# A change to a kernel

A Trainium2 kernel in raw Bass. Each change is traced through the code before it is run; then its result is given, and at the end why.

## The inputs

From the reference program:

~~~python
D_MODEL = 1024
BATCH = 1
SEQ = 256
DEPTH = 1
DEC_BATCH = 8
DEC_SEQ = 4
PAST_LEN = 256
PAGE_SIZE = 128
HEAD_DIM = 64
DSA_GROUPS = ((128, 1), (512, 4), (2048, 16))
DSA_HEADS = 4
DSA_BLOCK = 128
MOBA_HEADS = 4
MOBA_BLOCK = 256
MOBA_TOPK = 3
MOBA_Q_CHUNK = 64
ROT_DIM = HEAD_DIM // 4
ROPE_THETA = 500000.0
D_FF = -(-8 * D_MODEL // (3 * 256)) * 256
N_DSA_GROUPS = len(DSA_GROUPS)
DSA_WIDTH = N_DSA_GROUPS * DSA_HEADS * HEAD_DIM
DSA_OUT = DSA_HEADS * HEAD_DIM
MOBA_WIDTH = MOBA_HEADS * HEAD_DIM
W_IN_SPLITS = [DSA_WIDTH, 2 * DSA_WIDTH, 3 * DSA_WIDTH, 3 * DSA_WIDTH + MOBA_WIDTH,
               3 * DSA_WIDTH + 2 * MOBA_WIDTH, 3 * DSA_WIDTH + 3 * MOBA_WIDTH,
               3 * DSA_WIDTH + 3 * MOBA_WIDTH + D_MODEL]
W_IN_COLS = 3 * DSA_WIDTH + 3 * MOBA_WIDTH + 2 * D_MODEL
LN_EPS = 1e-5
ALPHA = (2 * DEPTH) ** 0.25
BETA = (8 * DEPTH) ** -0.25
kernel_name = "dilated_moba_gated_deepnorm_decoder_step"
_drawn_inputs = setup_inputs
def setup_inputs(seed: int = 0) -> dict:
    key = jax.random.key(seed)
    ks = jax.random.split(key, 24)
    f32 = jnp.float32
    nrm = lambda k, shape, s: jax.random.normal(k, shape, f32) * s
    n_pages = PAST_LEN // PAGE_SIZE
    n_used = DEC_BATCH * n_pages
    n_phys = n_used + max(1, n_used // 4)
    page_table = jax.random.permutation(ks[0], n_phys)[:n_used].reshape(DEC_BATCH, n_pages).astype(jnp.int32)
    lw = [min(w, PAST_LEN) for w, _ in DSA_GROUPS]
    return {
        'x_prompt': nrm(ks[1], (BATCH, SEQ, D_MODEL), 1.0),
        'x_sample': nrm(ks[2], (DEC_BATCH, DEC_SEQ, D_MODEL), 1.0),
        'cache_kv_a0': nrm(ks[3], (DEPTH, DEC_BATCH, lw[0], 2, DSA_HEADS, HEAD_DIM), 1.0),
        'cache_kv_a1': nrm(ks[4], (DEPTH, DEC_BATCH, lw[1], 2, DSA_HEADS, HEAD_DIM), 1.0),
        'cache_kv_a2': nrm(ks[5], (DEPTH, DEC_BATCH, lw[2], 2, DSA_HEADS, HEAD_DIM), 1.0),
        'cache_kv_b': nrm(ks[6], (DEPTH, n_phys, PAGE_SIZE, 2, MOBA_HEADS, HEAD_DIM), 1.0),
        'page_table': page_table,
        'c_prompt': nrm(ks[7], (BATCH, D_MODEL), 1.0),
        'c_sample': nrm(ks[8], (DEC_BATCH, D_MODEL), 1.0),
        'w_ada': nrm(ks[9], (DEPTH, D_MODEL, 6 * D_MODEL), 0.5 * D_MODEL ** -0.5),
        'b_ada': nrm(ks[10], (DEPTH, 6 * D_MODEL), 0.02),
        'w_in': nrm(ks[11], (DEPTH, D_MODEL, W_IN_COLS), D_MODEL ** -0.5),
        'w_pa': nrm(ks[12], (DEPTH, DSA_OUT, D_MODEL), DSA_OUT ** -0.5),
        'w_pb': nrm(ks[13], (DEPTH, MOBA_WIDTH, D_MODEL), MOBA_WIDTH ** -0.5),
        'w_o': nrm(ks[14], (DEPTH, D_MODEL, D_MODEL), BETA * D_MODEL ** -0.5),
        'ln1_g': 1.0 + nrm(ks[15], (DEPTH, D_MODEL), 0.02),
        'ln1_b': nrm(ks[16], (DEPTH, D_MODEL), 0.02),
        'w_up': nrm(ks[17], (DEPTH, D_MODEL, 2 * D_FF), D_MODEL ** -0.5),
        'w_down': nrm(ks[18], (DEPTH, D_FF, D_MODEL), BETA * D_FF ** -0.5),
        'ln2_g': 1.0 + nrm(ks[19], (DEPTH, D_MODEL), 0.02),
        'ln2_b': nrm(ks[20], (DEPTH, D_MODEL), 0.02),
    }
def setup_inputs(seed=0):
    import zlib
    import numpy as np
    out = dict(_drawn_inputs(seed))
    spreads = {}
    factors = {'cache_kv_b': 6.395, 'ln1_g': 7.707, 'ln1_b': 7.771, 'ln2_g': 8.014, 'ln2_b': 8.339}
    for name, (base, spread) in spreads.items():
        noise = np.random.default_rng([zlib.crc32(name.encode()), seed]).standard_normal(out[name].shape)
        drawn = base * np.exp(spread * noise) if base else spread * noise
        out[name] = __import__('jax').numpy.asarray(drawn.astype(out[name].dtype))
    for name, factor in factors.items():
        out[name] = (out[name] * factor).astype(out[name].dtype)
    return out
~~~

## The kernel

This version passes the check below. Parts that the changes do not touch are left out, as marked.

~~~python
import math
from contextlib import ExitStack
import concourse.bass as bass
from concourse import mybir
from concourse.alu_op_type import AluOpType as ALU
F32 = mybir.dt.float32
F32R = mybir.dt.float32r
ACT = mybir.ActivationFunctionType
D = 1024
KT = D // 128
PROMPT = 256
DEC_B, DEC_T = 8, 4
SAMPLE = DEC_B * DEC_T
TOK = PROMPT + SAMPLE
PAST = 256
PAGE = 128
N_PAGES = PAST // PAGE
# ... lines 18 to 20 left out
D_FF = -(-8 * D // (3 * 256)) * 256
# ... lines 22 to 27 left out
SCALE = E ** -0.5
NEG = -1.0e30
RAW = 3
SPLIT = 4
N_ADA0 = 8
MIX0 = N_ADA0
GATE0 = MIX0 + 24
ADA1 = GATE0 + 8
# ... lines 36 to 67 left out
    b, _, t = row_of(np.arange(128))
# ... lines 69 to 82 left out
C_ID, C_ONE, C_COS, C_SIN = 0, 128, 256, 256 + TOK
C_MS = 256 + 2 * TOK
# ... lines 85 to 88 left out
C_EPS = C_MB0 + 128
C_SELM = C_EPS + 1
C_SEL = C_SELM + 8
C_END = C_SEL + SAMPLE
# ... lines 93 to 110 left out
NEW_COL = [128, 416, 512, 800]
# ... lines 112 to 121 left out
        self.sem, self.n = sem, 0
# ... lines 123 to 136 left out
    return sum(len(heads) for _, _, heads in UNITS[:u])
def keys_of(u):
    br, t, _ = UNITS[u]
# ... lines 140 to 142 left out
def build(nc, x_prompt, x_sample, cache_a, cache_rows, cache_b, page_table, c_prompt, c_sample, w_ada, b_ada, w_in,
# ... lines 144 to 148 left out
    def sb(name, shape, dt=F32, offset=None):
        size = 4
        for n in shape[1:]:
            size *= n
        if offset is None:
            offset = at[0]
            at[0] += (size + 31) // 32 * 32
        return nc.alloc_sbuf_tensor_at(name, list(shape), dt, offset=offset), offset
    xT, _ = sb("xT", [128, KT, TOK])
    act_hi, _ = sb("act_hi", [128, KT, TOK], F32R)
    act_lo, _ = sb("act_lo", [128, KT, TOK], F32R)
    raw, _ = sb("raw", [128, RAW, 2048])
    w_hi, _ = sb("w_hi", [128, SPLIT, 1024], F32R)
    w_lo, _ = sb("w_lo", [128, SPLIT, 1024], F32R)
    cst, _ = sb("cst", [128, C_END])
    qkvg, o_qkvg = sb("qkvg", [128, 32, TOK])
    kvin, _ = sb("kvin", [128, 2, 6, 256])
# ... lines 166 to 168 left out
    tmp, o_tmp = sb("tmp", [128, 3840])
    o_tokens, _ = sb("o_tokens", [128, 2, 2, 256])
    mod, _ = sb("mod", [128, 48, 9])
    rowbuf, _ = sb("rowbuf", [18, 3, 256])
    mod_t, _ = sb("mod_t", [128, 8, 9])
    c_hl, _ = sb("c_hl", [128, KT, 18], F32R)
    small, _ = sb("small", [128, 128])
    rows, _ = sb("rows", [64, 128])
    pages, _ = sb("pages", [1, DEC_B * N_PAGES], mybir.dt.int32)
    x_tok, _ = sb("x_tok", [128, 3, D], F32, o_tok)
    s_msk, _ = sb("s_msk", [128, 832], F32, o_tmp)
    s_prb, _ = sb("s_prb", [128, 832], F32, o_tmp + 832 * 4)
    s_prbT, _ = sb("s_prbT", [128, 10, 128], F32, o_qz)
    msk, _ = sb("msk", [128, 768], F32, o_tmp)
    prb, _ = sb("prb", [128, 2, 768], F32, o_tmp + 768 * 4)
    prbT, _ = sb("prbT", [128, 2, 768], F32, o_tmp + 3 * 768 * 4)
    oT_hi, _ = sb("oT_hi", [128, 4, TOK], F32R, o_kT)
    oT_lo, _ = sb("oT_lo", [128, 4, TOK], F32R, o_qz)
    assert 4 * TOK <= 2 * 832 and 4 * TOK <= 4 * 2 * 4 * 48
    f_hi, _ = sb("f_hi", [128, FT, TOK], F32R, o_qkvg)
    f_lo, _ = sb("f_lo", [128, FT, TOK], F32R, o_qkvg + FT * TOK * 4)
    assert o_qkvg + 2 * FT * TOK * 4 <= o_tok
    ln_rows, _ = sb("ln_rows", [128, 2, D], F32, o_tok)
    y_tok, _ = sb("y_tok", [128, 3, D], F32, o_tok + 2 * D * 4)
    silu_t, _ = sb("silu_t", [128, 2, TOK], F32, o_tmp)
# ... lines 194 to 200 stand in the diff
    shift, _ = sb("shift", [128, TOK], F32, o_tmp)
    off_mean, _ = sb("off_mean", [128, TOK], F32, o_tmp + TOK * 4)
    off_sq, _ = sb("off_sq", [128, TOK], F32, o_tmp + 2 * TOK * 4)
    h2_t, _ = sb("h2_t", [128, KT, TOK], F32, o_qkvg + 16 * TOK * 4)
    rope_t, _ = sb("rope_t", [128, 2, TOK], F32, o_tmp)
    ctok, _ = sb("ctok", [9, D], F32, o_tmp)
    c_t, _ = sb("c_t", [128, KT, 9], F32, o_tmp + 8 * TOK * 4)
    lnp, _ = sb("lnp", [128, 80])
    st6, _ = sb("st6", [128, 3, 4, 6])
    ident = cst[:, C_ID:C_ID + 128]
    ones = cst[:, C_ONE:C_ONE + 128]
    assert at[0] <= nc.sbuf_usable_end
    psum = nc.alloc_psum_tensor("psum", [128, 8, 512], F32)
    def sem(name):
        return nc.alloc_semaphore(name)
    const_in, x_in, c_in, rows_in, pages_in = sem("const_in"), sem("x_in"), sem("c_in"), sem("rows_in"), sem("pages_in")
    ln_rows_in = sem("ln_rows_in")
    raw_in = [sem(f"raw_in{i}") for i in range(RAW)]
    kv_in = [sem(f"kv_in{i}") for i in range(KV_PLACES)]
    tables_in, moved, masked_s, sel_done, ln1_ready = (sem(n) for n in ("tables_in", "moved", "masked_s", "sel_done", "ln1_ready"))
    stored, y_stored = sem("stored"), sem("y_stored")
    hi_ready, lo_ready, half_used = sem("hi_ready"), sem("lo_ready"), sem("half_used")
    acc_free = [sem("acc_free0"), sem("acc_free1")]
# ... lines 224 to 227 left out
    ada_done, ada_row, ada_turned, ada_mod = sem("ada_done"), sem("ada_row"), sem("ada_turned"), sem("ada_mod")
# ... lines 229 to 245 left out
        "sums_done", "off_ready", "var_ready", "std_ready", "rstd_ready"))
    centred = sem("centred")
    centred_s, h2s_ready, pool_step, x1_scaled = (sem(n) for n in ("centred_s", "h2s_ready", "pool_step", "x1_scaled"))
# ... lines 249 to 254 stand in the diff
    sp_past, pe_past, dve_past = sem("sp_past"), sem("pe_past"), sem("dve_past")
    def halves_of(n):
        if isinstance(n, int) and n >= DOWN0:
# ... lines 258 to 260 left out
    def raw_need(n, slot):
        extra = sum(1 for m in (PAB0, PAB0 + 1) if m % RAW == slot and n >= m)
        return 16 * (n // RAW + 1 + extra)
    MIX_TRIPS = 4
    UP_PAIRS = 3
    UP_TRIPS = PAIRS // UP_PAIRS
    w_in_v = w_in.rearrange("(k p) n -> p k n", p=128)
    w_ada_v = w_ada.rearrange("(k p) n -> p k n", p=128)
# ... lines 269 to 273 left out
    def raw8(slot):
        return raw[:, slot, :].rearrange("p (k n) -> p k n", k=8)
    def raw_half(n_static_slot, hh, by_rows):
        if by_rows:
            return raw[:, n_static_slot, 1024 * hh:1024 * hh + 1024]
        return raw8(n_static_slot)[:, :, 128 * hh:128 * hh + 128]
    def kv_place(b, kind):
        if kind == 0:
            return b % 4, b // 4
        place = (0, 1, 4)[b % 3]
# ... lines 284 to 290 stand in the diff
        return t[:, slot, :].rearrange("p (k n) -> p k n", k=8)
    def split_hi(act, nb, slot4, rslot, hh, need, by_rows=False):
        act.wait_ge(raw_in[rslot], need)
        if not isinstance(nb, int) or nb >= SPLIT:
            act.wait_ge(half_used, nb - SPLIT + 1)
        nc.scalar.activation(part(w_hi, slot4, by_rows), raw_half(rslot, hh, by_rows), ACT.Copy).then_inc(hi_ready, 1)
    def split_lo(dve, nb, slot4, rslot, hh, by_rows=False):
        dve.wait_ge(hi_ready, nb + 1)
        nc.vector.tensor_tensor(part(w_lo, slot4, by_rows), raw_half(rslot, hh, by_rows),
                                part(w_hi, slot4, by_rows).bitcast(F32), ALU.subtract).then_inc(lo_ready, 1)
    def halves(first, last):
        out = []
        for n in range(first, last):
            by_rows = PAB0 <= n < WO0 or n >= DOWN0
            for hh in range(1 if n >= DOWN0 and (n - DOWN0) % 6 == 5 else 2):
                nb = halves_of(n) + hh
                out.append((nb, nb % SPLIT, n % RAW, hh, by_rows, raw_need(n, n % RAW)))
# ... lines 308 to 310 left out
    def hi_static(act, nb):
        if nb in ALL:
            _, s, r, hh, by, need = ALL[nb]
            split_hi(act, nb, s, r, hh, need, by)
    def lo_static(dve, nb):
        if nb in ALL:
            _, s, r, hh, by, need = ALL[nb]
            split_lo(dve, nb, s, r, hh, by)
# ... lines 319 to 323 left out
    AHEAD = SPLIT
    block = ctx.enter_context(nc.Block())
    @block.sync
    def _(sp):
# ... lines 328 to 354 stand in the diff
            sp.dma_start(dst[:, 1:3, :], cache_a[1][b, :, kind, :].rearrange("(n p) c -> p n c", p=128)).then_inc(s, 16)
            src = cache_a[2][b, :, kind, :].rearrange("(g r) c -> g r c", r=16)[:, 0:4, :]
            sp.dma_start(dst[0:64, 5, :], src).then_inc(s, 16)
            for j in range(N_PAGES):
                page = sp.value_load(pages[0:1, N_PAGES * b + j:N_PAGES * b + j + 1], min_val=0, max_val=cache_b.shape[0] - 1)
                sp.dma_start(dst[:, 3 + j, :], cache_b[bass.ds(page, 1), :, kind, :].rearrange("a p c -> (a p) c")).then_inc(s, 16)
        def load_static(n):
            if n < ADA1:
                col = 3072 + 256 * (n - GATE0)
                load(n, n % RAW, w_in_v[:, :, col:col + 256], raw8(n % RAW), False)
            elif n < PAB0:
                j = 20 + n - ADA1
                load(n, n % RAW, w_ada_v[:, :, 256 * j:256 * j + 256], raw8(n % RAW), False)
            elif n < WO0:
                j = n - PAB0
                dst = raw[:, n % RAW, :].rearrange("p (k n) -> p k n", k=4)
                load(n, n % RAW, w_pa_v[:, :, 512 * j:512 * j + 512], dst[:, 0:2, :], False)
                sp.dma_start(dst[:, 2:4, :], w_pb_v[:, :, 512 * j:512 * j + 512]).then_inc(raw_in[n % RAW], 16)
            elif n < ADA2:
                j = n - WO0
                load(n, n % RAW, w_o_v[:, :, 256 * j:256 * j + 256], raw8(n % RAW), False)
            else:
# ... lines 377 to 394 stand in the diff
        load_static(GATE0 + 6)
        for b in range(3, DEC_B):
            sp.wait_ge(pv_s, b - 2)
            load_kv(b, 1)
            load_static(GATE0 + 4 + b)
        for n in range(GATE0 + 4 + DEC_B, UP0):
            load_static(n)
        with sp.Fori(0, UP_TRIPS) as i:
            for k in range(6):
                n = UP0 + k
                col = sp.snap((i * 3 + k // 2) * 256 + (D_FF if k % 2 == 0 else 0))
                sp.wait_ge(lo_ready, i * 12 + 2 * (n - RAW + 1))
                sp.sem_inc(sp_past, 1)
                sp.dma_start(raw8(n % RAW), w_up_v[:, :, bass.ds(col, 256)]).then_inc(raw_in[n % RAW], 16)
        for n in range(UP0 + 6 * UP_TRIPS, DOWN0):
            k = n - UP0
            col = (k // 2) * 256 + (D_FF if k % 2 == 0 else 0)
            load(n, n % RAW, w_up_v[:, :, col:col + 256], raw8(n % RAW), False)
        for n in range(DOWN0, DOWN0 + 12):
            c, hcol = (n - DOWN0) % 6, (n - DOWN0) // 6
            nk = min(4, FT - 4 * c)
            dst = raw[:, n % RAW, 0:512 * nk].rearrange("p (k n) -> p k n", k=nk)
            load(n, n % RAW, w_down_v[:, 4 * c:4 * c + nk, 512 * hcol:512 * hcol + 512], dst, False)
# ... lines 418 to 426 left out
        sp.wait_ge(moved, 16 * 3 * DEC_B)
# ... lines 428 to 431 left out
    def unit_mm(pe, nb, slot, bank, rhs_ready=None, before=0):
# ... lines 433 to 447 left out
    def ada_turn(pe, a, bank, slot):
        pe.wait_ge(ada_row, a + 1)
        pe.sem_inc(pe_past, 1)
        for hh in range(2):
            mm = nc.tensor.transpose(psum[:, bank, 256 + 18 * hh:256 + 18 * hh + 18],
                                     rowbuf[:, slot, 128 * hh:128 * hh + 128], cst[0:18, 0:18])
        mm.then_inc(ada_turned, 1)
# ... lines 455 to 457 left out
    def _(pe):
# ... lines 459 to 463 left out
        pe.wait_ge(rows_in, 48)
        nc.tensor.transpose(psum[:, 1, 0:64], rows[:, :], cst[0:64, 0:64]).then_inc(turned_rows, 1)
        def turn_x():
# ... lines 467 to 473 left out
            for k in range(KT):
                mm = nc.tensor.transpose(psum[:, 0, SAMPLE * k:SAMPLE * k + SAMPLE],
                                         x_tok[0:SAMPLE, 2, 128 * k:128 * k + 128], cst[0:SAMPLE, 0:SAMPLE])
            mm.then_inc(turned_x, 1)
        pe.wait_ge(c_ready, 1)
        for a in range(N_ADA0):
            if a >= 3:
                pe.wait_ge(ada_mod, a - 2)
            for hh in range(2):
                ada_mm(pe, 2 * a + hh, (2 * a + hh) % SPLIT, 5 + a % 3, hh)
            if a >= 1:
                ada_turn(pe, a - 1, 5 + (a - 1) % 3, (a - 1) % 3)
# ... lines 486 to 488 left out
        ada_turn(pe, N_ADA0 - 1, 5 + (N_ADA0 - 1) % 3, (N_ADA0 - 1) % 3)
        def mix(i, first=False):
            for k in range(6):
                nb0 = i * 12 + 2 * (MIX0 + k)
                for hh in range(2):
                    slot = (2 * k + hh) % SPLIT
                    if k % 2 == 0:
                        u = i * 6 + (k + hh)
                        if not (first and k == 0):
                            pe.wait_ge(acc_free[hh], i * 3 + k // 2)
                        unit_mm(pe, nb0 + hh, slot, hh, h_lo if first and k == 0 and hh == 0 else None)
                    else:
                        a = i * 3 + (N_ADA0 + k // 2)
                        bank = (N_ADA0 + k // 2) % 3
# ... lines 503 to 519 stand in the diff
                        pe.wait_ge(v_tok, j - 1)
                else:
                    pe.wait_ge(roped, k_blk(g, hp) + 1 if g < 3 else 15 + hp)
                    if j >= 2:
                        pe.wait_ge(k_tok, j - 1)
                blk = (v_blk if kind == 0 else k_blk)(g, hp)
# ... lines 526 to 531 stand in the diff
        def keys_turn(idx):
            b, hp = idx // 2, idx % 2
            if hp == 0:
                place, before = kv_place(b, 0)
                pe.wait_ge(kv_in[place], 16 * KV_LOADS * (before + 1))
# ... lines 537 to 539 left out
            for n, (tile, nr, _) in enumerate(kv_pieces()):
                bank = 4 + 2 * hp + (n >= 3)
                col = 128 * n if n < 3 else (0, 64, 192)[n - 3]
                mm = nc.tensor.transpose(psum[:, bank, col:col + nr], kv_tile(b, 0)[0:nr, tile, 128 * hp:128 * hp + 128],
                                         cst[0:nr, 0:nr])
            mm.then_inc(kt_turned, 1)
        def sample_scores(idx):
# ... lines 547 to 550 left out
            for g, (c0, n, bank, o0) in enumerate(((0, 160, 2, 0), (160, 288, 2, 160), (448, 96, 3, 0), (544, 288, 3, 96))):
                w = qz[:, g, hp, b % 4, 16 * half:16 * half + 32]
                mm = nc.tensor.matmul(psum[r0:r0 + 32, bank, o0:o0 + n], w, kT[:, hp, c0:c0 + n],
# ... lines 554 to 556 left out
        for idx in range(2 * DEC_B + 1):
            if idx < 2 * DEC_B:
# ... lines 559 to 568 left out
        def sample_values(b):
# ... lines 570 to 577 left out
            place, before = kv_place(b, 1)
            pe.wait_ge(kv_in[place], 16 * KV_LOADS * (before + 1))
# ... lines 580 to 631 left out
        for s in range(16):
            u = 24 + s
            pe.wait_ge(acc_free[s % 2], u // 2)
# ... lines 635 to 667 left out
        for h in range(4):
# ... lines 669 to 675 left out
            for m in range(4):
                n = 4 * h + m
                if n < 2:
                    pe.wait_ge(acc_free[n], 20)
# ... lines 680 to 711 left out
        pe.wait_ge(ada_mod, 22)
# ... lines 713 to 715 left out
        def up_pair(j, first=False):
# ... lines 717 to 743 left out
        def down_mm(hcol, kk, m):
# ... lines 745 to 752 left out
            elif kk == FT - 2:
                mm.then_inc(down_done, 1)
        for hcol in range(2):
            for kk in range(0, FT if hcol == 0 else FT - 6, 2):
                pe.wait_ge(lo_ready, 2 * DOWN0 + 11 * hcol + kk // 2 + 1)
                if hcol == 0:
                    pe.wait_ge(f_lo_ready, kk + 2)
                if hcol == 0 and kk == 0:
                    pe.wait_ge(f_ready, 2 * PAIRS)
                if hcol == 1 and kk == 0:
                    pe.wait_ge(ada_mod, 24)
                for m in range(4):
                    down_mm(hcol, kk, m)
                if hcol == 1 and kk == 4:
# ... lines 767 to 769 left out
        for m in range(4):
            for kk in range(FT - 6, FT, 2):
                down_mm(1, kk, m)
# ... lines 773 to 776 left out
    def _(act):
# ... lines 778 to 781 left out
        for nb in range(AHEAD):
            hi_static(act, nb)
        def ada_rows(a, bank, slot, used):
# ... lines 785 to 792 stand in the diff
                    act.wait_ge(turned_x, j + 1)
                    nc.scalar.activation(xT[:, 4 * j:4 * j + 4, 0:128], psum[:, 1 + j, :].rearrange("p (k c) -> p k c", c=128),
                                         ACT.Copy).then_inc(x_ready_act, 1)
# ... lines 796 to 802 stand in the diff
                    nb = nb0 + hh
                    if k % 2 == 0 and kinds[k // 2]:
                        act.wait_ge(half_used, nb + 1)
                        blk = i * 6 + (k + hh)
                        nc.scalar.activation(block_at(qkvg, blk), psum[:, hh, 0:TOK], ACT.Copy).then_inc(evicted, 1)
                    elif k % 2 == 1 and hh == 1:
                        a8 = N_ADA0 + k // 2
# ... lines 810 to 827 stand in the diff
            if idx >= 2:
                act.wait_ge(scored_s, idx - 1)
            nc.scalar.activation(kT[:, hp, 0:128], psum[:, 4 + 2 * hp, 0:128], ACT.Copy)
            nc.scalar.activation(kT[:, hp, 160:416], psum[:, 4 + 2 * hp, 128:384], ACT.Copy).then_inc(kt_x, 1)
        for br, (c0, c1) in enumerate(((0, 544), (544, 832))):
            act.wait_ge(max_s, br + 1)
            nc.scalar.activation(s_prb[:, c0:c1], s_msk[:, c0:c1], ACT.Exp, bias=small[:, 4 + br:5 + br], scale=SCALE,
                                 accum_out=small[:, 6 + br:7 + br]).then_inc(exp_s, 1)
        def softmax_exp(u):
# ... lines 837 to 840 left out
            for i in range(len(UNITS[u][2])):
                r, n = rows_before(u) + i, keys_of(u)
                act.wait_ge(maxed, r + 1)
                nc.scalar.activation(prb[:, u % 2, i * n:i * n + n], msk[:, i * n:i * n + n], ACT.Exp,
                                     bias=small[:, 16 + r:17 + r], scale=SCALE, accum_out=small[:, 32 + r:33 + r]).then_inc(exped, 1)
# ... lines 846 to 853 left out
        for s in range(16):
            if s >= 14:
                act.wait_ge(acc_free[s % 2], (24 + s) // 2)
            act.wait_ge(half_used, 2 * GATE0 + s + 1)
            if s == 8:
                act.wait_ge(tok_turned, 16)
            nc.scalar.activation(qkvg[:, gate_slot(s), :], psum[:, s % 2, 0:TOK], ACT.Copy).then_inc(acc_free[s % 2], 1)
            hi_static(act, 2 * GATE0 + s + AHEAD)
# ... lines 862 to 879 left out
            nc.scalar.activation(oT_hi[:, 2 * br:2 * br + 2, 0:PROMPT], psum[:, 3 - br, :].rearrange("p (k c) -> p k c", c=PROMPT),
                                 ACT.Copy).then_inc(oT_h, 1)
        oT_leading(0)
# ... lines 883 to 899 stand in the diff
            if h % 2 == 1:
                for m in range(2 * h - 2, 2 * h + 2):
# ... lines 902 to 906 left out
        for m in range(KT):
            hi_static(act, 2 * WO0 + m + AHEAD)
# ... lines 909 to 921 left out
        hi_static(act, 2 * ADA2 + AHEAD)
        nc.scalar.activation(small[:, 70:71], cst[:, C_EPS:C_EPS + 1], ACT.Sqrt)
# ... lines 924 to 927 left out
        nc.scalar.activation(rstd[:], off_sq[:], ACT.Sqrt, bias=cst[:, C_EPS:C_EPS + 1]).then_inc(std_ready, 1)
        hi_static(act, 2 * ADA2 + 1 + AHEAD)
        ada_rows(22, 7, 22 % 3, 2 * ADA2 + 2)
        ada_rows(23, 5, 23 % 3, 2 * ADA2 + 4)
        for m in range(KT):
            act.wait_ge(h2_ready, m + 1)
            nc.scalar.activation(act_hi[:, m, 0:PROMPT], h2_t[:, m, 0:PROMPT], ACT.Identity,
                                 bias=mod[:, 24 + m, 0:1]).then_inc(h2_hi, 1)
# ... lines 936 to 957 left out
        for j in range(3):
            up_pair(j, j, 0)
            if j == 1:
                act.wait_ge(x1_scaled, 1)
                for m in range(KT):
                    nc.scalar.activation(xT[:, m, :], xT[:, m, :], ACT.Identity, bias=lnp[:, 72 + m:73 + m],
                                         scale=lnp[:, 64 + m:65 + m]).then_inc(x1_ready, 1)
# ... lines 965 to 969 left out
        for nb in range(2 * DOWN0, LAST + 1):
            hi_static(act, nb + AHEAD)
# ... lines 972 to 976 left out
        nc.scalar.activation(small[:, 70:71], cst[:, C_EPS:C_EPS + 1], ACT.Sqrt)
        for t in range(3):
            nt = 128 if t < 2 else SAMPLE
            act.wait_ge(var2, t + 1)
            nc.scalar.activation(small[0:nt, 60 + t:61 + t], small[0:nt, 51 + 2 * t:52 + 2 * t], ACT.Sqrt,
                                 bias=cst[0:nt, C_EPS:C_EPS + 1]).then_inc(std2, 1)
            if t < 2:
                act.wait_ge(rs2, t + 1)
                nc.scalar.activation(y_tok[:, t, 0:512], y_tok[:, t, 0:512], ACT.Identity,
                                     bias=small[:, 66 + t:67 + t], scale=small[:, 63 + t:64 + t]).then_inc(y_norm, 1)
    @block.vector
    def _(dve):
        V = nc.vector
        def link(ins):
            dve_link.up(ins)
            dve.wait_ge(dve_link.sem, dve_link.n)
# ... lines 993 to 995 left out
        V.tensor_copy(lnp[:, 0:64], psum[:, 1, 0:64]).then_inc(rows_ready, 1)
        for nb in range(AHEAD):
# ... lines 998 to 1003 stand in the diff
            src = psum[:, bank, 256:292].rearrange("p (k h c) -> p k c h", k=2, h=2)
            V.tensor_reduce(dst, src, mybir.AxisListType.X, ALU.add).then_inc(ada_mod, 1)
        def add_bias(b0, b1, a_done):
            dve.wait_ge(ada_mod, a_done)
            link(V.tensor_tensor(mod[:, b0:b1, :], mod[:, b0:b1, :],
                                 lnp[:, b0:b1].unsqueeze(2).broadcast_to([128, b1 - b0, 9]), ALU.add))
        def modulate_samples(dst, src, sh, sc):
            by_b = lambda i: mod[:, 8 * i:8 * i + 8, 1:9].unsqueeze(3).broadcast_to([128, KT, DEC_B, DEC_T])
            d4 = dst[:, :, PROMPT:TOK].rearrange("p k (b t) -> p k b t", t=DEC_T)
            s4 = src[:, :, PROMPT:TOK].rearrange("p k (b t) -> p k b t", t=DEC_T)
            link(V.tensor_tensor(d4, s4, by_b(sc), ALU.mult))
            link(V.tensor_tensor(d4, d4, by_b(sh), ALU.add))
        def modulate_prompt(dst, src, m, sh, sc, done):
            V.tensor_scalar(dst[:, m, 0:PROMPT], src[:, m, 0:PROMPT], mod[:, 8 * sc + m, 0:1], mod[:, 8 * sh + m, 0:1],
                            ALU.mult, ALU.add).then_inc(done, 1)
        def rest_of(src, m, leading, done):
# ... lines 1020 to 1030 stand in the diff
                                  psum[:, 3 + j, :].rearrange("p (k c) -> p k c", c=128)).then_inc(x_ready_dve, 1)
# ... lines 1032 to 1039 stand in the diff
        for k in range(KT + 1):
            if k < KT:
# ... lines 1042 to 1047 stand in the diff
            V.stream_shuffle(rope_t[:, hh, :], psum[:, hh, 0:TOK], SWAP).then_inc(acc_free[hh], 1)
            dve.wait_ge(acc_free[hh], turn + 1)
            V.tensor_tensor(rope_t[:, hh, :], rope_t[:, hh, :], cst[:, C_SIN:C_SIN + TOK], ALU.mult).then_inc(sin_done, 1)
        def rope_last(blk, ru, hh):
# ... lines 1052 to 1058 stand in the diff
                    if k % 2 == 0 and kinds[k // 2]:
                        rope_first(rope_base + k + hh, hh, i * 3 + k // 2)
# ... lines 1061 to 1088 stand in the diff
            for hp in range(2):
                for h2 in range(2):
                    dst = qz[E * h2:E * h2 + E, g, hp, :, :].rearrange("p q (s c) -> p q s c", c=16)
                    dst = dst[:, :, 0:3:2, 8 * hp + 4 * h2:8 * hp + 4 * h2 + 4]
                    src = qkvg[E * h2:E * h2 + E, q_blk(g, hp), PROMPT:TOK].rearrange("p (s q t) -> p q s t", s=2, t=4)
                    V.tensor_copy(dst, src)
                last = V.tensor_copy(kT[:, hp, NEW_COL[g]:NEW_COL[g] + SAMPLE], qkvg[:, k_blk(g, hp), PROMPT:TOK])
# ... lines 1096 to 1104 stand in the diff
            if idx >= 2:
                dve.wait_ge(scored_s, idx - 1)
            V.tensor_copy(kT[:, hp, 448:512], psum[:, 5 + 2 * hp, 0:64])
            V.tensor_copy(kT[:, hp, 544:800], psum[:, 5 + 2 * hp, 64:320]).then_inc(kt_y, 1)
        dve.wait_ge(scored_s, 2 * DEC_B)
        for j, (c0, c1, bank, o0) in enumerate(((0, 448, 2, 0), (448, 544, 3, 0), (544, 832, 3, 96))):
            ins = V.tensor_tensor_reduce(s_msk[:, c0:c1], psum[:, bank, o0:o0 + c1 - c0], cst[:, C_MS + c0:C_MS + c1],
                                         1.0, -3.0e38, ALU.add, ALU.max, small[:, j:j + 1])
            link(ins)
        link(V.tensor_tensor(small[:, 1:2], small[:, 0:1], small[:, 1:2], ALU.max))
        V.tensor_scalar(small[:, 4:5], small[:, 1:2], -SCALE, None, ALU.mult).then_inc(max_s, 1)
        V.tensor_scalar(small[:, 5:6], small[:, 2:3], -SCALE, None, ALU.mult).then_inc(max_s, 1)
        def softmax_max(u):
# ... lines 1118 to 1124 left out
            for i in range(len(heads)):
                r = rows_before(u) + i
                src = psum[:, 2:4, :].rearrange("p b c -> p (b c)")[:, 512 * i:512 * i + n]
                link(V.tensor_tensor_reduce(msk[:, i * n:i * n + n], src, cst[:, m0:m0 + n], 1.0, -3.0e38, ALU.add, ALU.max,
                                            small[:, 112 + r:113 + r]))
                V.tensor_scalar(small[:, 16 + r:17 + r], small[:, 112 + r:113 + r], -SCALE, None, ALU.mult).then_inc(maxed, 1)
# ... lines 1131 to 1147 left out
        def own_rows(half):
# ... lines 1149 to 1152 left out
            for br in range(2):
                ins = V.tensor_tensor(o_masked[:, half, 256 * br:256 * br + 256].rearrange("p (j e) -> p j e", e=E),
# ... lines 1155 to 1160 left out
        for s in range(16):
            lo_static(dve, 2 * GATE0 + s + AHEAD)
            if s == 1:
                dve.wait_ge(exp_s, 2)
                link(V.reciprocal(small[:, 10:12], small[:, 6:8]))
                for br, (c0, c1) in enumerate(((0, 544), (544, 832))):
                    V.tensor_scalar(s_prb[:, c0:c1], s_prb[:, c0:c1], small[:, 10 + br:11 + br], None, ALU.mult).then_inc(prob_s, 1)
# ... lines 1168 to 1183 left out
        for nb in range(2 * ADA1, 2 * ADA1 + 4):
# ... lines 1185 to 1188 left out
        for h in range(4):
            dve.wait_ge(gate_ready, (1, 3, 3, 5)[h])
            for m in range(4):
# ... lines 1192 to 1200 left out
                V.tensor_tensor(dst, psum[:, PAB_BANK[m], 0:TOK], gate, ALU.mult).then_inc(gated_ready, 1)
# ... lines 1202 to 1207 left out
        def residual(m, bank, gi, done):
# ... lines 1209 to 1213 left out
            V.scalar_tensor_tensor(xT[:, m, 0:PROMPT], psum[:, bank, 0:PROMPT], mod[:, 8 * gi + m, 0:1], xT[:, m, 0:PROMPT],
                                   ALU.mult, ALU.add).then_inc(done, 1)
# ... lines 1216 to 1231 left out
        def h2_rest(m):
            dve.wait_ge(h2_hi, m + 1 if m < 3 else m + 2)
            V.scalar_tensor_tensor(act_lo[:, m, 0:PROMPT], h2_t[:, m, 0:PROMPT], mod[:, 24 + m, 0:1], act_hi[:, m, 0:PROMPT].bitcast(F32),
                                   ALU.add, ALU.subtract).then_inc(h2_lo, 1)
        for m in range(KT + 1):
            if m in (4, 6):
                dve.wait_ge(centred, m // 2 - 1)
            if m < KT:
                V.scalar_tensor_tensor(h2_t[:, m, 0:PROMPT], xT[:, m, 0:PROMPT], mod[:, 32 + m, 0:1], rstd[:, 0:PROMPT],
                                       ALU.mult, ALU.mult).then_inc(h2_ready, 1)
# ... lines 1242 to 1256 left out
        def up_pair(j, k):
            for q in range(4):
                nb = j * 4 + (2 * UP0 + q)
                fi = j * 2 + (q - 2)
                if q >= 2:
# ... lines 1262 to 1265 left out
                    V.tensor_tensor(f_t[:, q - 2, :], psum[:, q % 2, 0:TOK], silu_t[:, q - 2, :], ALU.mult).then_inc(f_ready, 1)
# ... lines 1267 to 1288 left out
        for nb in range(2 * DOWN0, 2 * DOWN0 + 11):
            lo_static(dve, nb + AHEAD)
        second(0)
        for nb in range(2 * DOWN0 + 11, LAST + 1):
# ... lines 1293 to 1315 left out
        def biased(t, c0, c1):
            nt = 128 if t < 2 else SAMPLE
            dve.wait_ge(dve_link.sem, dve_link.n)
            V.scalar_tensor_tensor(y_tok[0:nt, t, c0:c1], y_tok[0:nt, t, c0:c1], small[0:nt, 63 + t:64 + t],
                                   ln_rows[0:nt, 1, c0:c1], ALU.mult, ALU.add).then_inc(y_done, 1)
        for t in range(3):
# ... lines 1322 to 1324 left out
            V.scalar_tensor_tensor(small[0:nt, 66 + t:67 + t], small[0:nt, 50 + 2 * t:51 + 2 * t], -1.0, small[0:nt, 63 + t:64 + t],
                                   ALU.mult, ALU.mult).then_inc(rs2, 1)
# ... lines 1327 to 1335 left out
    def _(pool):
        nc.gpsimd.memset(qz[:], 0.0).then_inc(qz_zero, 1)
        def cos_mult(blk, ru):
            pool.wait_ge(evicted, ru + 1)
            nc.gpsimd.tensor_tensor(block_at(qkvg, blk), block_at(qkvg, blk), cst[:, C_COS:C_COS + TOK], ALU.mult).then_inc(cos_done, 1)
        pool.wait_ge(tables_in, 16)
# ... lines 1342 to 1345 left out
        nc.gpsimd.tensor_scalar(xT[:], xT[:], ALPHA, None, ALU.mult).then_inc(x_scaled, 1)
        pool.wait_ge(k_tok, 8)
        pool.wait_ge(v_tok, 8)
        for kind in range(2):
            for g in range(4):
# ... lines 1351 to 1353 left out
                pool.dma_start(dst[:, :, kind, :], tok[:, lo // 128:2, kind, cols]).then_inc(stored, 16)
        for kind in range(2):
# ... lines 1356 to 1359 left out
        for m in range(KT):
            pool.wait_ge(gated_ready, 8 * (m // 4) + 4 + m % 4 + 1)
            nc.gpsimd.tensor_tensor(qkvg[:, m, :], qkvg[:, m, :], gated[:, m % 4, :], ALU.add).then_inc(merged, 1)
# ... lines 1363 to 1386 left out
        nc.gpsimd.tensor_tensor(hs4, hs4, by_batch(3), ALU.add).then_inc(h2s_ready, 1)
# ... lines 1388 to 1390 left out
        nc.gpsimd.tensor_tensor(xT[:], xT[:], rstd[:].unsqueeze(1).broadcast_to([128, KT, TOK]), ALU.mult).then_inc(x1_scaled, 1)
        pool.wait_ge(stored, 16 * N_POOL_STORES)
        pool.dma_start(ln_rows[:, 0, :], ln2_g.broadcast_to([128, D])).then_inc(ln_rows_in, 16)
        pool.dma_start(ln_rows[:, 1, :], ln2_b.broadcast_to([128, D])).then_inc(ln_rows_in, 16)
# ... lines 1395 to 1400 left out
        for t in range(2):
            y = y_tok[:, t, 0:512]
            pool.wait_ge(y_norm, t + 1)
            nc.gpsimd.tensor_tensor(y, y, ln_rows[:, 0, 0:512], ALU.mult).then_inc(y_gained, 1)
            pool.wait_ge(y_gained, t + 1)
            nc.gpsimd.tensor_tensor(y, y, ln_rows[:, 1, 0:512], ALU.add).then_inc(y_done_pool, 1)
# ... lines 1407 to 1412 left out
def kernel(**inputs):
# ... lines 1414 to 1423 left out
    const = nc.dram_tensor("in_const", (128, C_END), F32, kind="ExternalInput").ap()
# ... lines 1425 to 1437 left out
~~~

## The check

Each version is built for the chip and then run in the instruction-level simulator with its race detector on. The run must end, and the outputs must be finite and agree with the reference within bounds. A version can fail by a data race, a semaphore race, a deadlock, NaN or inf, wrong values, a read of memory that it has not written, or a refusal by the build. The simulator fills memory that was never written with NaN and refuses most reads of bytes that still belong to an earlier tile.

## Change 1, to the kernel above

~~~diff
--- before.py
+++ after.py
@@ -194,7 +194,8 @@
     f_t, _ = sb("f_t", [128, 2, TOK], F32, o_tmp + 2 * TOK * 4)
     rstd, _ = sb("rstd", [128, TOK], F32, o_tmp + 4 * TOK * 4)
     h_t, _ = sb("h_t", [128, 2, TOK], F32, o_tmp + 5 * TOK * 4)
-    k_more, _ = sb("k_more", [128, 2, 6, 256], F32, o_tmp)
+    k_early, _ = sb("k_early", [128, 6, 256], F32, o_qkvg + 24 * TOK * 4)
+    k_late, _ = sb("k_late", [128, 6, 256], F32, o_tmp)
     v_more, _ = sb("v_more", [128, 6, 256], F32, o_kT)
     o_masked, _ = sb("o_masked", [128, 2, 512], F32, o_qkvg + 8 * TOK * 4)
     gated, _ = sb("gated", [128, 4, TOK], F32, o_tmp)
@@ -249,6 +250,7 @@
     x1_ready, h2_ready, h2_hi, h2_lo = (sem(n) for n in ("x1_ready", "h2_ready", "h2_hi", "h2_lo"))
     silu_ready, f_ready, f_hi_ready, f_lo_ready = sem("silu_ready"), sem("f_ready"), sem("f_hi_ready"), sem("f_lo_ready")
     down_done, z2_ready, z2_turned = sem("down_done"), sem("z2_ready"), sem("z2_turned")
+    masks_in = sem("masks_in")
     z2_kept, y_gained, y_done_pool = sem("z2_kept"), sem("y_gained"), sem("y_done_pool")
     var2, std2, rs2, y_norm, y_done = sem("var2"), sem("std2"), sem("rs2"), sem("y_norm"), sem("y_done")
     dve_link = Count(sem("dve_link"))
@@ -284,7 +286,7 @@
         return place, b // 3 + (2 if place < 2 else 0)
     def kv_tile(b, kind):
         place, _ = kv_place(b, kind)
-        return kvin[:, place, :, :] if place < 2 else k_more[:, place - 2, :, :] if place < 4 else v_more
+        return kvin[:, place, :, :] if place < 2 else (k_early, k_late, v_more)[place - 2]
     def part(t, slot, by_rows):
         if by_rows:
             return t[:, slot, :]
@@ -328,27 +330,38 @@
         sp.dma_start(cst[:, 0:C_COS], const[:, 0:C_COS]).then_inc(const_in, 16)
         sp.dma_start(ctok[0:1, :], c_prompt).then_inc(c_in, 16)
         sp.dma_start(ctok[1:9, :], c_sample).then_inc(c_in, 16)
-        sp.dma_start(rows[0:48, :], b_ada.rearrange("a (j p) -> (a j) p", p=128)).then_inc(rows_in, 16)
-        sp.dma_start(rows[48:56, :], ln1_g.rearrange("a (j p) -> (a j) p", p=128)).then_inc(rows_in, 16)
-        sp.dma_start(rows[56:64, :], ln1_b.rearrange("a (j p) -> (a j) p", p=128)).then_inc(rows_in, 16)
-        sp.dma_start(pages[:], page_table.rearrange("b n -> (b n)").unsqueeze(0)).then_inc(pages_in, 16)
         def load(n, slot, src, dst, first_use):
             if not first_use:
                 sp.wait_ge(lo_ready, halves_of(n - RAW + 1))
             sp.dma_start(dst, src).then_inc(raw_in[slot], 16)
         for n in range(MIX0):
             load(n, n % RAW, w_ada_v[:, :, 256 * n:256 * n + 256], raw8(n % RAW), n < RAW)
+            if n == 0:
+                sp.dma_start(rows[0:48, :], b_ada.rearrange("a (j p) -> (a j) p", p=128)).then_inc(rows_in, 16)
+                sp.dma_start(rows[48:56, :], ln1_g.rearrange("a (j p) -> (a j) p", p=128)).then_inc(rows_in, 16)
+                sp.dma_start(rows[56:64, :], ln1_b.rearrange("a (j p) -> (a j) p", p=128)).then_inc(rows_in, 16)
+            if n == 2:
+                sp.dma_start(pages[:], page_table.rearrange("b n -> (b n)").unsqueeze(0)).then_inc(pages_in, 16)
             if n == 3:
                 sp.dma_start(x_tok[:, 0:2, :], x_prompt.rearrange("a (t p) d -> p (a t) d", p=128)).then_inc(x_in, 16)
                 sp.dma_start(x_tok[0:SAMPLE, 2, :], x_sample.rearrange("b t d -> (b t) d")).then_inc(x_in, 16)
-        sp.dma_start(cst[:, C_COS:C_END], const[:, C_COS:C_END]).then_inc(tables_in, 16)
-        with sp.Fori(0, MIX_TRIPS) as i:
+        load(MIX0, MIX0 % RAW, w_in_v[:, :, 0:256], raw8(MIX0 % RAW), False)
+        sp.dma_start(cst[:, C_COS:C_MS], const[:, C_COS:C_MS]).then_inc(tables_in, 16)
+        def mix_loads(i):
             for k in range(6):
                 col = sp.snap((i * 3 + (k // 2 if k % 2 == 0 else N_ADA0 + k // 2)) * 256)
                 sp.wait_ge(lo_ready, i * 12 + 2 * (MIX0 + k - RAW + 1))
                 sp.sem_inc(sp_past, 1)
                 src = (w_in_v if k % 2 == 0 else w_ada_v)[:, :, bass.ds(col, 256)]
                 sp.dma_start(raw8((MIX0 + k) % RAW), src).then_inc(raw_in[(MIX0 + k) % RAW], 16)
+        def mix_load_first(k):
+            n, col = MIX0 + k, 256 * (k // 2 if k % 2 == 0 else N_ADA0 + k // 2)
+            load(n, n % RAW, (w_in_v if k % 2 == 0 else w_ada_v)[:, :, col:col + 256], raw8(n % RAW), False)
+        for k in range(1, 6):
+            mix_load_first(k)
+        with sp.Fori(1, MIX_TRIPS) as i:
+            mix_loads(i)
+        sp.dma_start(cst[:, C_MS:C_END], const[:, C_MS:C_END]).then_inc(masks_in, 16)
         def load_kv(b, kind):
             dst, s = kv_tile(b, kind), kv_in[kv_place(b, kind)[0]]
             sp.dma_start(dst[:, 0, :], cache_a[0][b, :, kind, :]).then_inc(s, 16)
@@ -377,18 +390,22 @@
                 j = 22 + n - ADA2
                 load(n, n % RAW, w_ada_v[:, :, 256 * j:256 * j + 256], raw8(n % RAW), False)
         sp.wait_ge(pages_in, 16)
-        for b in range(2):
+        load_static(GATE0)
+        for b in range(3):
             load_kv(b, 0)
-        for n in range(GATE0, GATE0 + 5):
-            load_static(n)
+        load_static(GATE0 + 1)
         sp.wait_ge(roped, 16)
-        for b in range(2, DEC_B):
+        for b in range(3, DEC_B):
             if b >= 4:
                 sp.wait_ge(kt_turned, 2 * (b - 4) + 2)
             load_kv(b, 0)
+            if b == 4:
+                load_static(GATE0 + 2)
         for b in range(2):
             sp.wait_ge(kt_turned, 2 * (4 + b) + 2)
             load_kv(b, 1)
+        load_static(GATE0 + 3)
+        load_static(GATE0 + 4)
         load_static(GATE0 + 5)
         sp.wait_ge(scored_s, 2 * DEC_B)
         load_kv(2, 1)
@@ -503,17 +520,15 @@
                         if hh == 0:
                             pe.wait_ge(ada_mod, a - 2)
                         ada_mm(pe, nb0 + hh, slot, 5 + bank, hh)
-                if k % 2 == 0 and k >= 2:
+                if k % 2 == 0 and not (first and k == 0):
                     ada_turn(pe, i * 3 + (N_ADA0 + k // 2 - 1), 5 + (N_ADA0 + k // 2 - 1) % 3, (N_ADA0 + k // 2 - 1) % 3)
-            ada_turn(pe, i * 3 + (N_ADA0 + 2), 5 + (N_ADA0 + 2) % 3, (N_ADA0 + 2) % 3)
         mix(0, True)
         with pe.Fori(1, MIX_TRIPS) as i:
             mix(i)
-        pe.wait_ge(ada_mod, N_ADA0 + 12)
         for j in range(8):
             g, hp = j // 2, j % 2
             for kind in range(2):
-                bank = 2 + (j % 2) * 2 + kind
+                bank = 2 * (j % 2) + kind
                 if kind == 0:
                     pe.wait_ge(acc_free[hp], v_blk(g, hp) // 2 + 1)
                     if j >= 2:
@@ -526,6 +541,9 @@
                 for t in range(2):
                     nc.tensor.transpose(psum[:, bank, 128 * t:128 * t + 128], qkvg[:, blk, 128 * t:128 * t + 128], ident)
                 nc.tensor.transpose(psum[0:SAMPLE, bank, 256:384], qkvg[:, blk, PROMPT:TOK], ident).then_inc(tok_turned, 1)
+            if j == 1:
+                ada_turn(pe, N_ADA0 + 11, 5 + (N_ADA0 + 11) % 3, (N_ADA0 + 11) % 3)
+        pe.wait_ge(ada_mod, N_ADA0 + 12)
         pe.wait_ge(v_tok, 8)
         pe.wait_ge(k_tok, 8)
         pe.wait_ge(qz_ready, 1)
@@ -785,8 +803,11 @@
             act.wait_ge(half_used, used)
             nc.scalar.activation(rowbuf[:, slot, :], psum[0:18, bank, 0:256], ACT.Copy).then_inc(ada_row, 1)
         for a in range(N_ADA0):
-            hi_static(act, 2 * a + AHEAD)
+            if a < N_ADA0 - 1:
+                hi_static(act, 2 * a + AHEAD)
             ada_rows(a, 5 + a % 3, a % 3, 2 * a + 2)
+            if a == N_ADA0 - 1:
+                hi_static(act, 2 * a + AHEAD)
             hi_static(act, 2 * a + 1 + AHEAD)
             if a == 5:
                 for j in range(2):
@@ -796,7 +817,7 @@
         for k in range(KT):
             act.wait_ge(h_ready, k + 1)
             nc.scalar.activation(act_hi[:, k, :], qkvg[:, k, :], ACT.Copy).then_inc(h_hi, 1)
-        def mix(i, kinds):
+        def mix(i, kinds, last=False):
             for k in range(6):
                 nb0 = i * 12 + 2 * (MIX0 + k)
                 for hh in range(2):
@@ -810,18 +831,21 @@
                         ada_rows(None, 5 + a8 % 3, a8 % 3, nb + 1)
                     kk = k + 2
                     rslot = (MIX0 + kk) % RAW
-                    split_hi(act, nb + AHEAD, (2 * k + hh) % SPLIT, rslot, hh, (i * 2 + ((MIX0 + kk) // RAW + 1)) * 16)
+                    if not (last and k == 5):
+                        split_hi(act, nb + AHEAD, (2 * k + hh) % SPLIT, rslot, hh, (i * 2 + ((MIX0 + kk) // RAW + 1)) * 16)
         with act.Fori(0, 2) as i:
             mix(i, (True, True, True))
         mix(2, (False, False, False))
-        mix(3, (True, True, False))
+        mix(3, (True, True, False), True)
         for j in range(8):
             act.wait_ge(tok_turned, 2 * j + 1)
-            bank = 2 + (j % 2) * 2
+            bank = 2 * (j % 2)
             nc.scalar.activation(tok[:, 0:2, 1, 128 * j:128 * j + 128],
                                  psum[:, bank, 0:256].rearrange("p (t c) -> p t c", t=2), ACT.Copy)
             nc.scalar.activation(tok[0:SAMPLE, 2, 1, 128 * j:128 * j + 128], psum[0:SAMPLE, bank, 256:384],
                                  ACT.Copy).then_inc(v_tok, 1)
+        for nb in range(2 * GATE0 + 2, 2 * GATE0 + 4):
+            hi_static(act, nb)
         for idx in range(2 * DEC_B):
             b, hp = idx // 2, idx % 2
             act.wait_ge(kt_turned, idx + 1)
@@ -883,17 +907,17 @@
         act.wait_ge(sel_done, 1)
         nc.scalar.activation(oT_hi[:, :, PROMPT:TOK], psum[:, 7, 0:4 * SAMPLE].rearrange("p (k c) -> p k c", c=SAMPLE),
                              ACT.Copy).then_inc(oT_h, 1)
+        hi_static(act, 2 * ADA1 + AHEAD)
         ada_rows(20, 5, 20 % 3, 2 * ADA1 + 2)
         oT_leading(1)
         act.wait_ge(acc_free[0], 20)
         act.wait_ge(acc_free[1], 20)
-        hi_static(act, 2 * ADA1 + AHEAD)
+        hi_static(act, 2 * ADA1 + 1 + AHEAD)
+        hi_static(act, 2 * ADA1 + 2 + AHEAD)
+        hi_static(act, 2 * ADA1 + 3 + AHEAD)
         sigmoids(12, 16)
-        hi_static(act, 2 * ADA1 + 1 + AHEAD)
         sigmoids(16, 18)
         sigmoids(22, 24)
-        hi_static(act, 2 * ADA1 + 2 + AHEAD)
-        hi_static(act, 2 * ADA1 + 3 + AHEAD)
         ada_rows(21, 4, 21 % 3, 2 * ADA1 + 4)
         for h in range(4):
             hi_static(act, 2 * PAB0 + h + AHEAD)
@@ -998,6 +1022,8 @@
             lo_static(dve, nb)
         dve.wait_ge(rows_ready, 1)
         V.tensor_scalar(lnp[:, 64:80], lnp[:, 48:64], ALPHA, None, ALU.mult).then_inc(ln1_ready, 1)
+        for c in (8, 32):
+            link(V.tensor_scalar_add(lnp[:, c:c + 8], lnp[:, c:c + 8], 1.0))
         def ada_add(a, bank):
             dve.wait_ge(ada_turned, a + 1)
             dst = mod[:, 2 * a:2 * a + 2, :] if isinstance(a, int) else mod[:, bass.ds(a * 2, 2), :]
@@ -1020,11 +1046,13 @@
             dve.wait_ge(leading, m + 1)
             V.tensor_tensor(act_lo[:, m, :], src[:, m, :], act_hi[:, m, :].bitcast(F32), ALU.subtract).then_inc(done, 1)
         for a in range(N_ADA0):
-            lo_static(dve, 2 * a + AHEAD)
-            lo_static(dve, 2 * a + 1 + AHEAD)
+            if a < N_ADA0 - 1:
+                lo_static(dve, 2 * a + AHEAD)
+                lo_static(dve, 2 * a + 1 + AHEAD)
             if a >= 1:
                 ada_add(a - 1, 5 + (a - 1) % 3)
             if a == 5:
+                add_bias(0, 8, 4)
                 for j in range(2):
                     dve.wait_ge(turned_x, j + 3)
                     V.tensor_copy(xT[:, 4 * j:4 * j + 4, 128:256],
@@ -1032,8 +1060,7 @@
                 dve.wait_ge(turned_x, 5)
                 V.tensor_copy(xT[:, :, PROMPT:TOK], psum[:, 0, 0:256].rearrange("p (k c) -> p k c", c=SAMPLE)).then_inc(x_ready_dve, 1)
         ada_add(N_ADA0 - 1, 5 + (N_ADA0 - 1) % 3)
-        add_bias(0, 16, 8)
-        link(V.tensor_scalar_add(mod[:, 8:16, :], mod[:, 8:16, :], 1.0))
+        add_bias(8, 16, 8)
         dve.wait_ge(x_ready_act, 2)
         dve.wait_ge(x_ready_dve, 3)
         modulate_samples(qkvg[:, 0:KT, :], xT[:, :, :], 0, 1)
@@ -1042,6 +1069,9 @@
                 modulate_prompt(qkvg, xT, k, 0, 1, h_ready)
             if k >= 1:
                 rest_of(qkvg, k - 1, h_hi, h_lo)
+            if k == 4:
+                lo_static(dve, 2 * N_ADA0 - 2 + AHEAD)
+        lo_static(dve, 2 * N_ADA0 - 1 + AHEAD)
         def rope_first(ru, hh, turn):
             dve.wait_ge(evicted, ru + 1)
             dve.sem_inc(dve_past, 1)
@@ -1052,7 +1082,7 @@
             dve.wait_ge(sin_done, ru + 1)
             dve.wait_ge(cos_done, ru + 1)
             V.tensor_tensor(block_at(qkvg, blk), block_at(qkvg, blk), rope_t[:, hh, :], ALU.add).then_inc(roped, 1)
-        def mix(i, rope_base, kinds):
+        def mix(i, rope_base, kinds, first=False, last=False):
             for k in range(6):
                 nb0 = i * 12 + 2 * (MIX0 + k)
                 for hh in range(2):
@@ -1061,28 +1091,21 @@
                     elif k % 2 == 0:
                         dve.wait_ge(half_used, nb0 + hh + 1)
                         V.tensor_copy(block_at(qkvg, i * 6 + (k + hh)), psum[:, hh, 0:TOK]).then_inc(acc_free[hh], 1)
-                    split_lo(dve, nb0 + hh + AHEAD, (2 * k + hh) % SPLIT, (MIX0 + k + 2) % RAW, hh)
+                    if not (last and k == 5):
+                        split_lo(dve, nb0 + hh + AHEAD, (2 * k + hh) % SPLIT, (MIX0 + k + 2) % RAW, hh)
                 if k % 2 == 1:
                     if kinds[k // 2]:
                         for hh in range(2):
                             rope_last(i * 6 + (k - 1 + hh), rope_base + k - 1 + hh, hh)
-                    if k >= 3:
+                    if not (first and k == 1):
                         ada_add(i * 3 + (N_ADA0 + k // 2 - 1), 5 + (N_ADA0 + k // 2 - 1) % 3)
-                    if k == 5:
-                        ada_add(i * 3 + (N_ADA0 + 2), 5 + (N_ADA0 + 2) % 3)
                     if kinds[k // 2]:
                         dve.wait_ge(roped, rope_base + k + 1)
         dve.wait_ge(tables_in, 16)
-        with dve.Fori(0, 2) as i:
-            mix(i, i * 6, (True, True, True))
+        mix(0, 0, (True, True, True), first=True)
+        mix(1, 6, (True, True, True))
         mix(2, 0, (False, False, False))
-        mix(3, 12, (True, True, False))
-        add_bias(16, 40, N_ADA0 + 12)
-        link(V.tensor_scalar_add(mod[:, 32:40, :], mod[:, 32:40, :], 1.0))
-        gain, bias = (lnp[:, c:c + 8].unsqueeze(2).broadcast_to([128, 8, 9]) for c in (48, 56))
-        link(V.tensor_tensor(mod_t[:, :, :], mod[:, 32:40, :], bias, ALU.mult))
-        link(V.tensor_tensor(mod[:, 24:32, :], mod[:, 24:32, :], mod_t[:, :, :], ALU.add))
-        link(V.tensor_tensor(mod[:, 32:40, :], mod[:, 32:40, :], gain, ALU.mult))
+        mix(3, 12, (True, True, False), last=True)
         dve.wait_ge(roped, 16)
         dve.wait_ge(qz_zero, 1)
         for g in range(4):
@@ -1096,9 +1119,19 @@
         last.then_inc(qz_ready, 1)
         for j in range(8):
             dve.wait_ge(tok_turned, 2 * j + 2)
-            bank = 3 + (j % 2) * 2
+            bank = 1 + 2 * (j % 2)
             V.tensor_copy(tok[:, 0:2, 0, 128 * j:128 * j + 128], psum[:, bank, 0:256].rearrange("p (t c) -> p t c", t=2))
             V.tensor_copy(tok[0:SAMPLE, 2, 0, 128 * j:128 * j + 128], psum[0:SAMPLE, bank, 256:384]).then_inc(k_tok, 1)
+            if j == 1:
+                ada_add(N_ADA0 + 11, 5 + (N_ADA0 + 11) % 3)
+        for nb in range(2 * GATE0 + 2, 2 * GATE0 + 4):
+            lo_static(dve, nb)
+        add_bias(16, 40, N_ADA0 + 12)
+        gain, bias = (lnp[:, c:c + 8].unsqueeze(2).broadcast_to([128, 8, 9]) for c in (48, 56))
+        link(V.tensor_tensor(mod_t[:, :, :], mod[:, 32:40, :], bias, ALU.mult))
+        link(V.tensor_tensor(mod[:, 24:32, :], mod[:, 24:32, :], mod_t[:, :, :], ALU.add))
+        link(V.tensor_tensor(mod[:, 32:40, :], mod[:, 32:40, :], gain, ALU.mult))
+        dve.wait_ge(masks_in, 16)
         for idx in range(2 * DEC_B):
             b, hp = idx // 2, idx % 2
             dve.wait_ge(kt_turned, idx + 1)
~~~

### Trace

1. The diff, in order.
   - `k_more` splits into `k_early` (from qkvg block 24) and `k_late` (at `o_tmp`).
   - New semaphore `masks_in`; `kv_tile` picks from three tiles.
   - SP: the `rows` and `pages` loads move later. Load 8 goes ahead of the tables, and `cst` is split at `C_MS`. The first mix trip is static, and `load_kv(2,0)` goes before the `roped` wait. Loads 34 to 36 are postponed.
   - PE: the last ada turn of each mix trip comes later, the `ada_mod` wait moves after the token loop, and token banks change from 2..5 to 0..3.
   - ACT: split order at a = 7, halves 66 and 67 after the token loop, token bank `2 * (j % 2)`, and the ADA1 splits earlier.
   - DVE: +1 folded into `lnp`, biases split up, lo splits moved, mix 0 and 1 unrolled, ada 19 at j = 1, token bank `1 + 2 * (j % 2)`, and a `masks_in` wait.

2. `k_early`. It takes 6*256*4 = 6144 bytes; a block is 288*4 = 1152 bytes, so blocks 24 to 29 are covered, the last one partly. Mix writes `i * 6 + (k + hh)`, at most 18+5 = 23, and h uses 0..7. Does anything use 24..29 when b = 2 is loaded? Printed writers of those blocks are gates and `f_lo`, both later. The ACT gate evictions follow `max_s`, hence `scored_s` 16. No overlap there.

3. `k_late` lies over `rope_t` at `o_tmp`. b = 3 is loaded after `sp.wait_ge(roped, 16)`, when all reads of `rope_t` are over. b = 6 and 7 wait for `kt_turned` 6 and 8, which cover the readers of b = 2 and 3.

4. SP mix loads. Load 8 waits for `lo_ready` 12, as did the loop form 2*(8-2). k = 1 gives n = 9 and column 2048 of `w_ada`, equal to the loop's (0*3+8)*256. `Fori(1, 4)` covers the other three trips. The counts match.

5. Constants. `masks_in` covers `C_MS:C_END`. DVE waits for it before its first mask read; the ACT Exp work follows through `max_s`, and the `C_EPS` reads come far later. `tables_in` still covers cos and sin, which is what the printed mix code reads.

6. Split counts. Last trip: nb0 = 52 + 2k. k = 4 makes splits 64 and 65, while k = 5 (62, 63) would make 66 and 67 and is skipped; both engines make them later with `range(66, 68)`. Load 33 goes out before the `roped` wait. Split 66 needs raw slot 0 at 192 and `half_used` 63, and both are reachable. The lines that build `ALL` are left out, so membership of 66 is not visible. Load 36 needs `lo_ready` 68, which DVE reaches before the key loop. Load 37 needs 70, from the gate loop as before. No cycle appears in these lines.

7. Biases. `lnp[:, 8:16]` and `[:, 32:40]` get +1 before being added to scale rows 8..15 and 32..39, replacing the separate additions to `mod`. `add_bias(0, 8, 4)` at a = 5 needs ada 0..3, already added. The values agree.

8. Ada turns. In trip i at k = 0, 2, 4 PE turns 3i+7, 3i+8 and 3i+9, skipping the first. i = 1, k = 0: a = 10, bank 6, matching 5+10%3. Last trip: 16, 17, 18, with 19 at j = 1. DVE adds 16, 17, 18 at k = 1, 3, 5 and 19 at j = 1. For `ada_mm` of 13 the wait is `ada_mod` 11, and 10 was added at i = 1, k = 1. Rowbuf slots are turned before they return. This order holds without a cycle.

9. Token banks. j = 0, kind 0 now writes bank 0 and kind 1 bank 1. These are the two banks the mix units use. What still reads them? i = 3, k = 4 puts blocks 22 and 23 into banks 0 and 1. With kinds `(True, True, False)` DVE evicts them by `V.tensor_copy(block_at(qkvg, i * 6 + (k + hh)), psum[:, hh, 0:TOK]).then_inc(acc_free[hh], 1)`. That is the twelfth increment of each `acc_free`.

10. Which wait holds PE back? For j = 0 it is `pe.wait_ge(acc_free[hp], v_blk(g, hp) // 2 + 1)`. The `w_in` layout gives q 0..5, k 6..11, v 12..17, so v_blk(0,0) = 12 and the wait is `acc_free[0]` >= 7. It guards the data of block 12 in SBUF, not bank 0. The unit at i = 3, k = 4 itself already required only 11, so 7 adds nothing. Kind 1 waits for `roped` 7 and writes bank 1. The `v_tok`/`k_tok` waits start at j = 2.

11. Could an earlier PE wait cover DVE's copies? After the k = 4 unit PE performs `ada_turn` 18, which waits for `ada_row` 19, an ACT increment at k = 3. It then does `ada_mm` 19 with `ada_mod` 17, from DVE's k = 1. Halves 62 and 63 need lo splits 62 and 63, and DVE issued these at k = 3 (58+4, 59+4). DVE's k = 4 copies come after all of these in its stream. No printed wait on PE reaches `acc_free` 12 before j = 0. The bodies of `unit_mm` and `ada_mm` are partly left out, but their data need is the splits just counted.

12. The old code held this shut twice: banks 2..5 were not accumulators, and `pe.wait_ge(ada_mod, N_ADA0 + 12)` followed DVE's last k = 5 work. Now that wait stands after the loop. Thus the transpose into `psum[:, 0, 0:128]` and DVE's read of `psum[:, 0, 0:TOK]` have no edge, and likewise bank 1. On the chip the copy may often finish first, but timing orders nothing. The Trainium skill's PSUM page says two engines on one bank and quadrant must be guarded by semaphore, since the hardware does not arbitrate.

13. Remaining places. From j = 2, banks 0..3 return under `v_tok`/`k_tok` j-1, matching the ACT and DVE bank formulas. Score banks 2 and 3 follow `v_tok` 8 and `k_tok` 8, and key banks 4..7 follow `ada_mod` 20. In ADA1, split 84 needs `half_used` 81, below the 82 that `ada_rows` 20 needs; 86 and 87 need 83 and 84, whose PE lines are left out.

14. Weighing. One fault has a full path: PE overwrites accumulator banks 0 and 1 at j = 0 while DVE's last evictions of blocks 22 and 23 are unordered with it. It comes before the ADA1 region. The forecast is a data race in PSUM reported at the start of the token transposes.

Verdict before the run: it fails with a data race (chance of passing: 10 in 100).

### Result

The version failed with a data race.

~~~text
PsumBankConflict: PSUM bank conflict (core 0): PE WRITE(psum) and the earlier DVE READ(psum) both use PSUM bank 0, partitions 0-31, and nothing orders them: the earlier instruction is DVE instruction #165 and engine PE is only synchronized with DVE instructions through #161.
Prior Instruction I-6384 : DVE TensorCopy wait:S[half_used]>=61 out=[dt.float32@qkvg_56_set+6336:[[9216, 128], [1, 288]]] in=[dt.float32@psum_set:[[4096, 128], [1, 288]]]  update:S[acc_free0]++1
Current Instruction I-1855 :  PE Matmult wait:S[acc_free0]>=7 out=[dt.float32@psum_set:[[4096, 128], [1, 128]]] in=[dt.float32@cst_55_set:[[3241, 128], [1, 128]], dt.float32@qkvg_56_set+3456:[[9216, 128], [1, 128]]] start_tensor_calc=True stop_tensor_calc=True is_transpose=True tile_size=(128, 128) tile_position=(0, 0) 
~~~

## Trying a fix

Steps 9 to 12 found this fault. Prior DVE I-6384 is the `tensor_copy` of block 22: 6336 / 288 = 22, after `half_used` 61. Current PE I-1855 transposes block 12, 3456 / 288, under `acc_free0` 7. Both banks need their twelfth increment, so PE waits for both before the token loop.

~~~diff
--- before.py
+++ after.py
@@ -526,4 +526,6 @@
         with pe.Fori(1, MIX_TRIPS) as i:
             mix(i)
+        pe.wait_ge(acc_free[0], 12)
+        pe.wait_ge(acc_free[1], 12)
         for j in range(8):
             g, hp = j // 2, j % 2
~~~

Four trips give three `acc_free` increments per bank, so 12 covers the last DVE reads, and later bank reuse follows `v_tok` and `k_tok`. Those copies need only units that PE has already issued, so no cycle arises. The gate evictions increment only after PE passes both waits. The remaining risk lies in left-out lines: whether `ALL` holds halves 66 and 67, and the PE order around ADA1. The odds are good. Chance of passing: 83 in 100.

The patched version passed the check.

The pass confirms that the two waits remove the reported conflict; the patched version was not run on a chip. They cure the fault and give up one overlap: the first transpose of j = 0 also waits for bank 1. The forecast's "Those copies need only units that PE has already issued" is false: the bank 1 copy also follows lo split 64, which waits for `hi_ready` 65. Each wait could instead stand directly before the first transpose into its own bank; no run tested that.

## Why change 1 failed

A wait that makes the source data ready does not free the PSUM bank that receives it, unless it also covers the other engines' last use of that bank. Before the change, the token transposes used banks 2 to 5, and `pe.wait_ge(ada_mod, N_ADA0 + 12)` stood before the loop.

The rule comes from the message and the Trainium skill's PSUM page. Hardware does not arbitrate, so overlap raises `PSUM_COLLISION` and readers mostly get wrong data. A chip is exposed whenever the timing overlaps (not run).

The trace in hindsight. The forecast was right. Steps 9 to 12 decided it, and the message bears out their path. One clause of step 12 is false as worded: banks 2 to 5 were not all free of accumulation, since bank 5 receives `ada_mm` products. There the old code relied on the `ada_mod` wait alone.

Recounted: 3·3+2 = 11 prior evictions per bank, splits 58+4 and 59+4 at k = 3, turns 16, 17, 18, `ada_row` 19, and load 36 at `lo_ready` 68.

Step 6 leaves `ALL` open, step 11 notes partly omitted `unit_mm` and `ada_mm` bodies, and step 13 leaves the PE lines for `half_used` 83 and 84 open. The message's "only synchronized with DVE instructions through #161" settles step 11 for this conflict. The patched version passed with the new token banks and the reordered loads, splits and turns kept, so together they clear the check; no run tested any of them alone.

To carry over. When a change moves PSUM work into banks that another phase still evicts, or moves a wait behind that work, count the semaphore value that frees the bank separately from the value that makes the source data ready.
